# A change to a kernel

A Trainium2 kernel in raw Bass. Each change is traced through the code before it is run; then its result is given, and at the end why.

## The inputs

From the reference program:

~~~python
D_MODEL = 1024
BATCH = 1
SEQ = 512
DEPTH = 1
DEC_BATCH = 8
DEC_SEQ = 8
PAST_LEN = 1024
PAGE_SIZE = 128
N_HEADS = 16
N_KV_HEADS = 2
HEAD_DIM = 64
GROUP = N_HEADS // N_KV_HEADS
WINDOW = 128
ATTN_BLOCK = WINDOW
Q_W = N_HEADS * HEAD_DIM
KV_W = N_KV_HEADS * HEAD_DIM
CONV_DIM = D_MODEL
CONV_WIDTH = 3
IN_SPLITS = (
    Q_W,
    Q_W + KV_W,
    Q_W + 2 * KV_W,
    Q_W + 2 * KV_W + CONV_DIM,
    Q_W + 2 * KV_W + 2 * CONV_DIM,
    Q_W + 2 * KV_W + 3 * CONV_DIM,
    Q_W + 2 * KV_W + 3 * CONV_DIM + D_MODEL,
)
IN_COLS = Q_W + 2 * KV_W + 3 * CONV_DIM + 2 * D_MODEL
N_EXPERTS = 64
TOP_K = 6
N_GROUPS = 8
TOPK_GROUPS = 4
EXPERT_FF = 256
SHARED_FF = 256
ROUTED_SCALE = 2.5
MOE_BLOCK = 128
PLE_DIM = 256
LN_EPS = 1e-5
DN_ALPHA = (2 * DEPTH) ** 0.25
DN_BETA = (8 * DEPTH) ** -0.25
kernel_name = "hybrid_swa_sink_shortconv_moe_deepnorm_step"
~~~

The reference program's inputs, by name, type and shape:

~~~text
x_prompt: float32 [1, 512, 1024]
x_sample: float32 [8, 8, 1024]
p_prompt: float32 [1, 1, 512, 256]
p_sample: float32 [1, 8, 8, 256]
state_win_k: float32 [1, 8, 128, 2, 64]
state_win_v: float32 [1, 8, 128, 2, 64]
state_conv: float32 [1, 8, 2, 1024]
w_in: float32 [1, 1024, 6400]
attn_sinks: float32 [1, 16]
conv_w: float32 [1, 3, 1024]
w_attn_out: float32 [1, 1024, 1024]
w_conv_out: float32 [1, 1024, 1024]
w_o: float32 [1, 1024, 1024]
ln1_g: float32 [1, 1024]
ln1_b: float32 [1, 1024]
w_router: float32 [1, 1024, 64]
router_bias: float32 [1, 64]
w_e_gate: float32 [1, 64, 1024, 256]
w_e_up: float32 [1, 64, 1024, 256]
w_e_down: float32 [1, 64, 256, 1024]
w_s_gate: float32 [1, 1024, 256]
w_s_up: float32 [1, 1024, 256]
w_s_down: float32 [1, 256, 1024]
w_ple_gate: float32 [1, 1024, 1024]
w_ple_proj: float32 [1, 256, 1024]
ln2_g: float32 [1, 1024]
ln2_b: float32 [1, 1024]
~~~

## The kernel

This version passes the check below. Parts that the changes do not touch are left out, as marked.

~~~python
from contextlib import ExitStack
import numpy as np
import concourse.bass as bass
from concourse import mybir
F32 = mybir.dt.float32
F32R = mybir.dt.float32r
BF16 = mybir.dt.bfloat16
I32 = mybir.dt.int32
U32 = mybir.dt.uint32
ALU = mybir.AluOpType
ACT = mybir.ActivationFunctionType
AX = mybir.AxisListType
P = 128
D = 1024
KC = D // P
SEQ, NB_S, S_S = 512, 8, 8
NS = NB_S * S_S
T = SEQ + NS
HALF = T // 2
NT = (T + P - 1) // P
N_HEADS, N_KV, HD = 16, 2, 64
NPAIR_H = N_HEADS // N_KV
WIN = 128
NBLK = SEQ // WIN
KEYS_S = WIN + NS
Q_W, KV_W = N_HEADS * HD, N_KV * HD
PLE = 256
NE, TOPK, NGRP, TOPG = 64, 6, 8, 4
FF = 256
ROUTED_SCALE = 2.5
ALPHA = 2 ** 0.25
LN_EPS = 1e-5
NPE = NE // 2
SLOT = 64
MAXPASS = NPE + T * TOPK // SLOT + 4
BIG = 1e30
PAD_V = 16000.0
COL_K, COL_CB = Q_W, Q_W + 2 * KV_W
COL_CC, COL_CH = COL_CB + D, COL_CB + 2 * D
COL_GA, COL_GC = COL_CB + 3 * D, COL_CB + 4 * D
GW = 256
Q_AT, GA_AT = (1, 2, 4, 6), (3, 5, 7, 8)
G_AO, G_C, G_GC, G_WO, G_END = 9, 13, 25, 33, 37
N_STEP = NBLK * NPAIR_H
N_UNITS = NT * D // GW
NSIG = 2
BUF_OF = (0, 1, 0, 1, 0, 1, 0, 2)
RING = (1, 0, 2)
GATE_SLOT = (1, 0, 0, 0)
TPAIR = 3
LAST_ORDER = (NT - 1, *range(NT - 1))
N_ON_PE = 4
def pack_constants():
    neg = -BIG
    ident = np.eye(P, dtype=np.float32)
    q, k = np.arange(P)[:, None] + P, np.arange(2 * P)[None]
    band = (q - k >= 0) & (q - k < WIN)
    first = band & (k >= P)
    mask_p = np.where(np.stack([first, band], 1), 0.0, neg).astype(np.float32).reshape(P, -1)
    row = np.arange(P)
    s_of = row % S_S
    mask_s = np.full((P, NB_S, KEYS_S), neg, np.float32)
    for b in range(NB_S):
        j = np.arange(WIN)[None]
        mask_s[:, b, :WIN] = np.where(j > s_of[:, None], 0.0, neg)
        for s in range(S_S):
            mask_s[:, b, WIN + b * S_S + s] = np.where(s <= s_of, 0.0, neg)
    sel16 = (np.arange(16)[None] == (row[:, None] // 64) * 8 + (row[:, None] % 64) // 8)
    first_part = np.concatenate([ident, mask_p, mask_s.reshape(P, -1), sel16.astype(np.float32)], 1)
    tri = (row[:, None] < row[None, :]).astype(np.float32)
    iota64 = np.tile(np.arange(64, dtype=np.float32), (P, 1))
    iota128 = np.tile(np.arange(128, dtype=np.float32), (P, 1))
    iota_pass = np.tile(np.arange(MAXPASS, dtype=np.float32), (P, 1))
    side = np.tile((np.arange(NE) % 2 * SLOT).astype(np.float32), (P, 1))
    tok = np.arange(NT)[None, :, None] * P + row[:, None, None]
    val = np.where(tok < T, tok * 8 + np.arange(TOPK)[None, None] + 8, 0).astype(np.float32).reshape(P, -1)
    ones = np.ones((P, P), np.float32)
    second_part = np.concatenate([tri, ones, iota64, iota128, iota_pass, side, val], 1)
    return np.ascontiguousarray(first_part, np.float32), np.ascontiguousarray(second_part, np.float32)
C1_W = P + 2 * 2 * P + NB_S * KEYS_S + 16
C2_W = P + P + 64 + P + MAXPASS + 64 + NT * TOPK
class Step:
    def __init__(self, base, it=0, per=0):
        self.base = base
        self.v = base + it * per
        self.par = base % 2
        self.half = base // 2 + it * (per // 2)
def decoder_step(nc, x_prompt, x_sample, p_prompt, p_sample, win_k, win_v, conv_state, w_in, sinks,
                 conv_w, w_ao, w_co, w_o, ln1_g, ln1_b, w_router, router_bias, w_eg, w_eu, w_ed,
# ... lines 90 to 92 left out
    with ctx:
        base0 = (nc.sbuf_base + 31) // 32 * 32
        def at(name, shape, dt, off):
            return nc.alloc_sbuf_tensor_at(name, shape, dt, offset=base0 + off)
        def sem(name):
            return ctx.enter_context(nc.semaphore(name))
# ... lines 99 to 137 left out
        def sm(name, shape, dt):
            size = {F32: 4, I32: 4, U32: 4, F32R: 4, BF16: 2}[dt] * int(np.prod(shape[1:]))
            t = at(name, shape, dt, small[0])
            small[0] += (size + 31) // 32 * 32
            return t
        ident = sm("ident", [P, P], F32)
# ... lines 144 to 162 left out
        eps = sm("eps", [P, 1], F32)
        mv = sm("mv", [P, NT, 2], F32)
        rstd = sm("rstd", [P, NT], F32)
# ... lines 166 to 172 left out
        stats = at("stats", [P, NT, 4, 6], F32, o_stats)
        proj = ctx.enter_context(nc.psum_tensor("proj", [P, 4, 512], F32))
        att = ctx.enter_context(nc.psum_tensor("att", [P, 4, 512], F32))
        def slot(i):
            return proj[:, 2 * i:2 * i + 2, 0:HALF]
# ... lines 178 to 202 left out
        o_w2, o_w1, o_w0, o_x = 20480, 69632, 118784, 167936
        res = at("res", [P, NT, D], F32, o_a)
# ... lines 205 to 232 left out
        def ppo_of(u):
            j, t = u // NT, u % NT
            return ppo[j // 2][0:ntok(t), t, j % 2 * GW:(j % 2 + 1) * GW]
        NTK = NT * TOPK
# ... lines 237 to 240 left out
        def rsm(name, shape, dt):
            size = {F32: 4, I32: 4, U32: 4, BF16: 2}[dt] * int(np.prod(shape[1:]))
            t = at(name, shape, dt, next_routing[0])
            next_routing[0] += (size + 31) // 32 * 32
            return t
# ... lines 246 to 259 left out
        eidx = rsm("eidx", [P, NT, 8], U32)
        eidx_f = rsm("eidx_f", [P, NT, TOPK], F32)
        xg = at("xg", [P, P, KC], F32, o_x + 32768)
        xt = at("xt", [P, KC, P], F32, o_x + 36864)
        ysb = at("ysb", [P, 2, D], F32, o_x + 16384)
        sg, h_e = (at(n, [P, FF], F32, o_x + 24576 + 1024 * i) for i, n in enumerate(("sg", "h_e")))
        ht_e = at("ht_e", [P, 2, P], F32, o_x + 26624)
        g2b2 = at("g2b2", [P, 2, D], F32, o_x)
        w_exp = [at(f"w_exp{i}", [P, 3, 2, KC * FF], F32, o) for i, o in enumerate((o_w0, o_w1, o_w2))]
        tri_b = rsm("tri_b", [P, P], BF16)
        ones_b = rsm("ones_b", [P, P], BF16)
        base64 = rsm("base64", [P, NPE], F32)
        nmax = rsm("nmax", [P, NPE], F32)
        npass_i = rsm("npass_i", [P, NPE], I32)
        npass_f = rsm("npass_f", [P, NPE], F32)
        cums = [rsm(f"cums{i}", [P, NPE], F32) for i in range(2)]
        slot_j, col_j, code_j = (rsm(n, [P, NTK], F32) for n in ("slot_j", "col_j", "code_j"))
        ssum = rsm("ssum", [P, NT], F32)
        tab_e = rsm("tab_e", [P, MAXPASS], F32)
        tab_i, tab_s = rsm("tab_i", [P, MAXPASS], I32), rsm("tab_s", [P, MAXPASS], I32)
        hot = rsm("hot", [P, NTK, NE], F32)
        assert next_routing[0] <= o_w1 + 32768
        gidx_col = [at(f"gidx_col{i}", [P, 1], U32, o_h + 22528 + 512 + 32 * i) for i in range(2)]
        sidx_col = [at(f"sidx_col{i}", [P, 1], U32, o_h + 22528 + 576 + 32 * i) for i in range(2)]
        x2_d = nc.dram_tensor("x2_rows", [T, D], F32)
        rows_d = nc.dram_tensor("expert_rows", [T * 8 + 1, D], F32)
        part = [at(f"part{t}", [P, TOPK, D], F32, o_w2 + 4 * TOPK * D * t) for t in range(NT)]
        def sum_banks(n):
            return (proj, att)[n // 2 % 2][:, n % 2 * 2:n % 2 * 2 + 2, :]
        def tile_bank(t):
            return proj[:, t, :] if t < 4 else att[:, 0, :]
        def sd_bank(n):
            return att[:, n % 4, :]
        def gate_bank(u):
            return proj[:, 2 + u % 2, 0:GW] if u < NT else att[:, 2 + u % 2, 0:GW]
        def wo_out(t, j):
            c0 = GW if j == 3 else 0
            return tile_bank(t)[0:ntok(t), c0:c0 + GW]
        ld_p, ld_pp, ld_res, ld_rt, ld_ln1, ld_ln2 = (sem(n) for n in ("ld_p", "ld_pp", "ld_res", "ld_rt", "ld_ln1", "ld_ln2"))
        passed = [sem(f"passed{i}") for i in range(5)]
        wo_ready, wo_read = sem("wo_ready"), sem("wo_read")
        p_tr, p_hi, p_lo = sem("p_tr"), sem("p_hi"), sem("p_lo")
        pp_hi_done, pp_lo_done, pp_mm, pp_read = (sem(n) for n in ("pp_hi_done", "pp_lo_done", "pp_mm", "pp_read"))
        sw_in = [sem(f"sw_in{i}") for i in range(3)]
        sw_hi_done, sw_lo_done, sd_lo_done = sem("sw_hi_done"), sem("sw_lo_done"), sem("sd_lo_done")
        lt_mm, lt_ready = sem("lt_mm"), sem("lt_ready")
        std_ready, var_ready, x2_ready, x2_out = (sem(n) for n in ("std_ready", "var_ready", "x2_ready", "x2_out"))
        x2_tr, x2_hi, x2_lo, rw_h, rw_ready = (sem(n) for n in ("x2_tr", "x2_hi", "x2_lo", "rw_h", "rw_ready"))
        rt_ready, sc_ready, sel_ready, rank_ready, rank_read = (sem(n) for n in (
# ... lines 309 to 320 left out
        y_mm, y_a, y_dv = sem("y_mm"), sem("y_a"), sem("y_dv")
        part_in = [sem(f"part_in{t}") for t in range(NT)]
        y_free, all_out, part_sum, part_added = (sem(n) for n in ("y_free", "all_out", "part_sum", "part_added"))
        y_done, y_out = sem("y_done"), sem("y_out")
# ... lines 325 to 327 left out
        QUADS = [(t, c) for t in range(NT) for c in range(2)]
        def at_step(n):
            return n // 8, n % 8 // 2, n // 8 * 2 + n % 2
        def ntok(t):
            return P if t < NT - 1 else NS
        def two(ap):
            return ap.rearrange("p (a n) -> p a n", a=2)
        def row(t, m):
            return t[:, bass.ds(m, 1), :].rearrange("p o n -> p (o n)")
        def halves(g):
            for i in range(2):
                raw, hi, lo = (t[:, g.par, :].rearrange("p (c x n) -> p c x n", c=KC, x=4) for t in (w_raw, w_hi, w_lo))
                yield raw[:, :, i:4:2, :], hi[:, :, 2 * i:2 * i + 2, :], lo[:, :, 2 * i:2 * i + 2, :]
        def split_hi(act, g, used=None, count=None):
            act.wait_ge(w_dma[g.par], (g.half + 1) * 32)
            if used is not None:
                act.wait_ge(used, count)
            elif g.base >= 2:
                act.wait_ge(mm_ready[1], g.v - 1)
            if g.base in Q_AT:
                for raw, hi, _ in halves(g):
                    last = nc.scalar.activation(hi, raw, ACT.Copy)
                last.then_inc(hi_done, 1)
            else:
                nc.scalar.activation(w_hi[:, g.par, :], w_raw[:, g.par, :], ACT.Copy).then_inc(hi_done, 1)
        def split_lo(dve, g):
            dve.wait_ge(hi_done, g.v + 1)
            if g.base in Q_AT:
                for raw, hi, lo in halves(g):
                    last = nc.vector.tensor_tensor(lo, raw, hi.bitcast(F32), ALU.subtract)
                last.then_inc(w_ready, 1)
            else:
                nc.vector.tensor_tensor(w_lo[:, g.par, :], w_raw[:, g.par, :], w_hi[:, g.par, :].bitcast(F32),
                                        ALU.subtract).then_inc(w_ready, 1)
        def past(e, i):
            e.sem_inc(passed[i], 1)
        def pass_counts(e, p):
            return e.value_load(n_pass[0:1, bass.ds(p, 1)], min_val=1, max_val=T // SLOT)
        def half_passes(e):
            return e.value_load(half_all[0:1, 0:1], min_val=NPE // 2, max_val=MAXPASS // 2 - 1)
        @block.sync
        def _(sp):
            def load(g, w, c0):
                src = w[0].rearrange("(c p) n -> p c n", p=P)[:, :, bass.ds(c0, GW)]
                if g.base >= 2:
                    sp.wait_ge(w_ready, g.v - 1)
                    if not isinstance(g.v, int):
                        past(nc.sync, 4)
                sp.dma_start(w_raw[:, g.par, :].rearrange("p (c n) -> p c n", c=KC),
                             src).then_inc(w_dma[g.par], 32)
# ... lines 378 to 428 left out
            for i in range(2):
                sp.wait_ge(mm_ready[i], G_WO)
            sp.dma_start(res[:, 0:NT - 1, :], xp).then_inc(ld_res, 16)
            sp.dma_start(res[0:NS, NT - 1, :], xs).then_inc(ld_res, 16)
            sp.wait_ge(mg_lo, KC)
            sp.dma_start(pp_raw[:, :, :], w_pp[0].rearrange("(c p) n -> p c n", p=P)).then_inc(ld_pp, 16)
# ... lines 435 to 447 left out
            for t in range(NT):
                w = ntok(t)
                sp.wait_ge(x2_ready, t + 1)
                sp.dma_start(x2_d[t * P:t * P + w, :], res[0:w, t, :]).then_inc(x2_out, 16)
            def load_gate(j):
                i = GATE_SLOT[j]
                sp.dma_start(pg_raw[i][:, :].rearrange("p (c n) -> p c n", c=KC),
                             w_pg[0].rearrange("(c p) n -> p c n", p=P)[:, :, j * GW:(j + 1) * GW]).then_inc(pw_in[i], 16)
            def load_part(p, i, n):
                k, e = ((0, 0), (0, 1), (1, 0), (1, 1), (2, 0), (2, 1))[n]
                w, c = ((w_eg, KC), (w_eu, KC), (w_ed, 2))[k]
                src = w[0][bass.ds(p * 2 + e, 1)].rearrange("o (r c) n -> r (o c n)", c=c)
                sp.dma_start(w_exp[i][:, k, e, :], src).then_inc(w_exp_in[n], 16)
            def part_landed(p, n):
                sp.wait_ge(w_exp_in[n], p * 16)
                if not isinstance(p, int):
                    past(nc.sync, 4)
# ... lines 465 to 477 left out
            def next_pair(p, i, before):
                done = sp.value_load(cum_pass[0:1, bass.ds(before, 1)], min_val=1, max_val=MAXPASS - 1)
                for first, freed in ((0, gate_mm), (2, gu_ready), (4, y_mm)):
                    sp.wait_ge(freed, done)
                    past(nc.sync, 4)
                    for n in range(first, first + 2):
                        part_landed(p, n)
                        load_part(p, i, n)
            def landed_and_load(p, parts):
                for n in parts:
                    part_landed(p, n)
                    load_part(p, BUF_OF[p], n)
# ... lines 490 to 497 left out
            load_gate(2)
            for p in range(3, 7):
                next_pair(p, BUF_OF[p], p - 2)
                if p == 4:
                    sp.wait_ge(u_ready, 3 * NT)
                    load_gate(3)
            sp.wait_ge(u_ready, 4 * NT)
            sp.wait_ge(res_done, 1)
            for n in range(6):
                part_landed(7, n)
                load_part(7, BUF_OF[7], n)
            with sp.Fori(0, (NPE - 8) // 3) as it:
                for i in range(3):
                    next_pair(it * 3 + (8 + i), RING[i], it * 3 + (5 + i))
            sp.wait_ge(all_out, 1)
            for t in LAST_ORDER:
                w = ntok(t)
                rows = rows_d[t * P * 8:(t * P + w) * 8, :].rearrange("(p j) n -> p j n", j=8)
                sp.dma_start(part[t][0:w, :, :], rows[:, 0:TOPK, :]).then_inc(part_in[t], 16)
            for n, t in enumerate(LAST_ORDER):
                w = ntok(t)
                sp.wait_ge(y_done, n + 1)
                dst = y_prompt[0, t * P:(t + 1) * P] if t < NT - 1 else y_sample.rearrange("b s n -> (b s) n")
                sp.dma_start(dst, res[0:w, t, :]).then_inc(y_out, 16)
            sp.wait_ge(y_out, NT * 16)
        @block.gpsimd
        def _(pool):
            nc.gpsimd.memset(k_t[:, 0:WIN], 0.0).then_inc(zeroed, 1)
            nc.gpsimd.memset(v_tok[:, 0, :], 0.0).then_inc(zeroed, 1)
            pool.wait_ge(kv_tok_ready, 1)
            pool.dma_start(nk_p[0, 0].rearrange("w g d -> w (g d)"), k_tok[:, 0, :]).then_inc(st_out, 16)
            pool.dma_start(nv_p[0, 0].rearrange("w g d -> w (g d)"), v_tok[:, NT - 1, :]).then_inc(st_out, 16)
            for b in range(NB_S):
                pool.dma_start(nk_s[0, b, WIN - S_S:WIN].rearrange("w g d -> w (g d)"),
                               k_tok[b * S_S:(b + 1) * S_S, 1, :]).then_inc(st_out, 16)
                pool.dma_start(nv_s[0, b, WIN - S_S:WIN].rearrange("w g d -> w (g d)"),
                               v_tok[b * S_S:(b + 1) * S_S, NT, :]).then_inc(st_out, 16)
            pool.wait_ge(cn_out, 1)
            pool.dma_start(nconv_p[0, 0], cn_tok[0:2, :]).then_inc(st_out, 16)
            pool.dma_start(nconv_s[0].rearrange("b j n -> (b j) n"), cn_tok[2:18, :]).then_inc(st_out, 16)
            pool.dma_start(rows_d[T * 8:T * 8 + 1, 0:P], ident[0:1, :]).then_inc(scattered, 16)
            for i in range(2):
                pool.wait_ge(sw_hi_done, i + 1)
                nc.gpsimd.tensor_tensor(sw_lo[i][:, :], sw_raw[i][:, :], sw_hi[i][:, :].bitcast(F32),
                                        ALU.subtract).then_inc(sw_lo_done, 1)
            def ple_product(u):
                o = ppo_of(u)
                w = ntok(u % NT)
                pool.wait_ge(u_sig, u + 1)
                nc.gpsimd.tensor_tensor(o, o, sig_g[0:w, u % NSIG, :], ALU.mult).then_inc(u_mul, 1)
# ... lines 548 to 558 left out
            def gather(k, i, n):
                nc.gpsimd.tensor_copy(gidx_col[i][:, :], tabx[:, bass.ds(k, 1)]).then_inc(idx_ready, 1)
                pool.wait_ge(idx_ready, n)
                past(nc.gpsimd, 3)
                pool.indirect_dma_start(out=xg[:, :, :].rearrange("p q c -> p (q c)"), out_offset=None, in_=x2_d[:, :],
                                        in_offset=bass.IndirectOffsetOnAxis(ap=gidx_col[i][:, 0:1], axis=0),
                                        bounds_check=T - 1, oob_is_err=False).then_inc(gathered, 16)
# ... lines 566 to 594 left out
        def _(act):
            act.dma_start(x_tok[:, 0, :], xp[:, 0, :]).then_inc(ld_xt[0], 16)
            act.dma_start(ident[:, :], const1[:, 0:P]).then_inc(ld_x, 16)
            for t in range(1, NT - 1):
                act.dma_start(x_tok[:, t, :], xp[:, t, :]).then_inc(ld_xt[t], 16)
# ... lines 600 to 613 left out
            def query(j):
                act.wait_ge(mm_ready[0], Q_AT[j] + 1)
                nc.scalar.activation(two(q_t[:, 2 * j, :]), slot(0), ACT.Copy, scale=HD ** -0.5).then_inc(mm_free[0], 1)
            def gate_row(j):
                act.wait_ge(mm_ready[1], GA_AT[j] + 1)
                nc.scalar.activation(two(gate_a[:, 2 * j + 1, :]), slot(1), ACT.Copy).then_inc(mm_free[1], 1)
# ... lines 620 to 656 left out
            nc.scalar.activation(s_s[:, :, :], s_s[:, :, :], ACT.Exp)
            nc.scalar.activation(es_s[:, :], nm_s[:, :], ACT.Exp, bias=sink_s[:, :]).then_inc(s_exp, 1)
            gate_row(3)
            act.wait_ge(s_tr, 1)
# ... lines 661 to 713 left out
            nc.scalar.activation(rw_hi[:, :, :], rw_raw[:, :, :], ACT.Copy).then_inc(rw_h, 1)
            def root(t):
                w = ntok(t)
                nc.scalar.activation(rstd[0:w, t:t + 1], mv[0:w, t, 1:2], ACT.Sqrt, bias=eps[0:w, :]).then_inc(std_ready, 1)
            for t in range(NT):
                act.wait_ge(var_ready, t + 1)
                root(t)
            for t in range(NT):
# ... lines 722 to 736 left out
            def gate_hi(j):
                i = GATE_SLOT[j]
                act.wait_ge(pw_in[i], 16 * max(j, 1))
                nc.scalar.activation(pg_hi[i][:, :], pg_raw[i][:, :], ACT.Copy).then_inc(pw_hi, 1)
# ... lines 741 to 751 left out
            def xt_half(k):
                act.wait_ge(xtr, k + 1)
                nc.scalar.activation(xt[:, 0:4, :].rearrange("p c n -> p (c n)"), proj[:, 0, :], ACT.Copy).then_inc(xt_a, 1)
            def gate_sigmoid(u):
                w = ntok(u % NT)
                act.wait_ge(u_ready, u + 1)
                if u >= NSIG:
                    act.wait_ge(u_mul, u - NSIG + 1)
                nc.scalar.activation(sig_g[0:w, u % NSIG, :], gate_bank(u)[0:w, :], ACT.Sigmoid).then_inc(u_sig, 1)
# ... lines 761 to 769 left out
            def passes(p):
                with act.Fori(0, pass_counts(act, p)):
                    k = act.snap(count, min_val=0, max_val=MAXPASS - 3)
                    side_of = act.snap(odd, min_val=0, max_val=1)
                    act.wait_ge(gate_mm, k + 1)
                    nc.scalar.activation(sg[:, :], att[:, 0, 0:FF], ACT.Sigmoid).then_inc(sg_ready, 1)
                    act.wait_ge(htr, k + 1)
                    nc.scalar.activation(ht_e[:, :, :].rearrange("p c n -> p (c n)"), att[:, 1, 0:FF], ACT.Copy).then_inc(ht_ready, 1)
                    xt_half(k + 1)
                    act.wait_ge(y_mm, k + 1)
                    act.wait_ge(y_free, k + 1)
                    past(nc.scalar, 0)
                    nc.scalar.activation(ysb[:, bass.ds(side_of, 1), 0:512].rearrange("p o n -> p (o n)"), proj[:, 2, :],
                                         ACT.Copy, scale=tabw[:, bass.ds(k, 1)]).then_inc(y_a, 1)
                    act.reg_add(count, count, 1)
                    act.reg_mul(odd, odd, -1)
                    act.reg_add(odd, odd, 1)
            for p in range(5):
                passes(p)
                if p in (1, 3):
                    gate_hi(2 + p // 3)
                if p in (0, 2, 4):
                    for u in range((1 + p // 2) * NT, (2 + p // 2) * NT):
                        gate_sigmoid(u)
            for i, g in enumerate((ln2_g, ln2_b)):
                act.dma_start(g2b2[:, i, :], g[0].partition_broadcast(P)).then_inc(ld_ln2, 16)
            with act.Fori(0, NPE - 5) as it:
                passes(it + 5)
            for n, t in enumerate(LAST_ORDER):
                act.wait_ge(var_ready, NT + n + 1)
                root(t)
        @block.tensor
        def _(pe):
            nc.tensor.sem_inc(u_done, 1)
            nc.tensor.sem_inc(mg_ready, 1)
            def chunk(g, i, c, src_hi, src_lo):
                if c == 0:
                    if i == 0:
                        pe.wait_ge(w_ready, g.v + 1)
                    if g.base >= 1:
                        pe.wait_ge(mm_free[i], g.v)
                for n, (w, x) in enumerate(((w_hi, src_hi), (w_hi, src_lo), (w_lo, src_hi))):
                    lhs = w[:, g.par, :].rearrange("p (c n) -> p c n", c=KC)[:, c, i * P:(i + 1) * P]
                    for a in range(2):
                        last = nc.tensor.matmul(proj[:, 2 * i + a, 0:HALF], lhs, x[:, c, a * HALF:(a + 1) * HALF],
                                                start=(c == 0 and n == 0), stop=(c == KC - 1 and n == 2))
                if c == KC - 1:
                    last.then_inc(mm_ready[i], 1)
                return last
            def group(g, src_hi, src_lo):
                for i in range(2):
                    for c in range(KC):
                        chunk(g, i, c, src_hi, src_lo)
            pe.wait_ge(ld_x, 16)
            for n, (t, c) in enumerate(QUADS):
                pe.wait_ge(ld_xt[t], 16)
                if n >= 4:
                    pe.wait_ge(x_lo, n - 3)
                w = ntok(t)
                for j in range(4):
                    k = 4 * c + j
                    last = nc.tensor.transpose(att[:, n % 4, j * P:j * P + w], x_tok[0:w, t, k * P:(k + 1) * P],
                                               ident[0:w, 0:w])
                last.then_inc(tr_x, 1)
            pe.wait_ge(x_lo, len(QUADS))
# ... lines 835 to 848 left out
            def fill(count):
                for _ in range(count):
                    n, i, c = todo.pop(0)
                    chunk(Step(n), i, c, h_hi, h_lo)
            def weighted(b):
                j, blk, _ = at_step(2 * b)
                pe.wait_ge(pt_read, 2 * b + 2)
                if b:
                    pe.wait_ge(o_lo, b)
                for c in range(2):
                    for e in range(2):
                        r = slice(e * HD, (e + 1) * HD)
                        last = nc.tensor.matmul(att[r, 3, 0:256], v_tok[:, blk + c, r],
                                                p_t[:, c, e, b % 2 * 2:b % 2 * 2 + 2, :].rearrange("p m q -> p (m q)"),
                                                start=(c == 0), stop=(c == 1))
                last.then_inc(pv_ready, 1)
            pe.wait_ge(ld_conv, 32)
            pe.wait_ge(ckt_ready, 1)
            for c in range(KC):
                nc.tensor.transpose(att[:, 2, c * 16:(c + 1) * 16], convraw[:, c * P:(c + 1) * P], ident[0:16, 0:16])
            nc.tensor.transpose(att[:, 2, P:P + 24], cwraw[:, :], ident[0:24, 0:24]).then_inc(tr_conv, 1)
            pe.wait_ge(zeroed, 2)
            pe.wait_ge(kv_tok_ready, 1)
# ... lines 872 to 953 left out
            def tile_products(g, t, x_hi_, x_lo_, out):
                w = ntok(t)
                whi, wlo = (m[:, g.par, :].rearrange("p (c n) -> p c n", c=KC) for m in (w_hi, w_lo))
                for c in range(KC):
                    for n, (x, v) in enumerate(((x_hi_, whi), (x_hi_, wlo), (x_lo_, whi))):
                        last = nc.tensor.matmul(out, x[:, c, t * P:t * P + w], v[:, c, :],
                                                start=(c == 0 and n == 0), stop=(c == KC - 1 and n == 2))
                return last
            def wide_products(whi, wlo, t, half, x_hi_, x_lo_, out):
                w = ntok(t)
                for c in range(2):
                    for n, (x, v) in enumerate(((x_hi_, whi), (x_hi_, wlo), (x_lo_, whi))):
                        last = nc.tensor.matmul(out, x[:, c, t * P:t * P + w], v[:, c, half * 512:(half + 1) * 512],
                                                start=(c == 0 and n == 0), stop=(c == 1 and n == 2))
                return last
# ... lines 969 to 1020 left out
            def logits_by_token():
                pe.wait_ge(lt_ready, 1)
                for t in range(NT):
                    w = ntok(t)
                    last = nc.tensor.transpose(att[0:w, 3, t * NE:(t + 1) * NE], lt[:, t * P:t * P + w], ident[0:NE, 0:NE])
                last.then_inc(rt_ready, 1)
            def shared_half(m, k, cs):
                whi, wlo = (v[k][:, :].rearrange("p (c n) -> p c n", c=KC) for v in (sw_hi, sw_lo))
                for c in cs:
                    for n, (v, x) in enumerate(((whi, xt_hi), (whi, xt_lo), (wlo, xt_hi))):
                        for a in range(2):
                            last = nc.tensor.matmul((proj, att)[m][:, 2 * k + a, 0:HALF], v[:, c, m * P:(m + 1) * P],
                                                    x[:, c, a * HALF:(a + 1) * HALF],
                                                    start=(c == 0 and n == 0), stop=(c == KC - 1 and n == 2))
                return last
# ... lines 1036 to 1052 left out
            def table_products(m):
                pe.wait_ge(tb_ready, m + 1)
                for j in range(TPAIR):
                    n = m * TPAIR + j
                    last = nc.tensor.matmul(proj[:, 1, 0:2 * MAXPASS], tab_a[:, m % 2, j, :],
                                            tab_b[:, m % 2, j, :, :].rearrange("p a n -> p (a n)"),
                                            start=(n == 0), stop=(n == NTK - 1))
                last.then_inc(tb_used, 1)
# ... lines 1061 to 1076 left out
            def turn(k, halves=(0, 1)):
                if 0 in halves:
                    pe.wait_ge(gathered, k * 16 + 16)
                for half in halves:
                    for c in range(4):
                        last = nc.tensor.transpose(proj[:, half, c * P:(c + 1) * P], xg[:, :, half * 4 + c], ident[:, :])
                if 1 in halves:
                    last.then_inc(xtr, 1)
# ... lines 1085 to 1105 left out
            def pair(p, i):
# ... lines 1107 to 1112 left out
                with pe.Fori(0, n_of_pair):
# ... lines 1114 to 1127 left out
                    for c in range(2):
                        last = nc.tensor.transpose(att[:, 1, c * P:(c + 1) * P], h_e[:, c:FF:2], ident[:, :])
                    last.then_inc(htr, 1)
                    turn(k + 1, (1,))
# ... lines 1132 to 1136 left out
                    for c in range(2):
                        for half in range(2):
                            for e in range(2):
                                last = nc.tensor.matmul(proj[e * SLOT:(e + 1) * SLOT, 2 + half, :],
                                                        ht_e[:, c, e * SLOT:(e + 1) * SLOT],
                                                        down[e][:, c, half * 512:(half + 1) * 512],
                                                        start=(c == 0), stop=(c == 1))
                    last.then_inc(y_mm, 1)
                    pe.reg_add(count, count, 1)
            for p in range(8):
                pair(p, BUF_OF[p])
                if p in (0, 2, 4):
                    for u in range((1 + p // 2) * NT, (2 + p // 2) * NT):
                        gate_unit(u)
                    pe.wait_ge(u_sig, (2 + p // 2) * NT)
            with pe.Fori(0, (NPE - 8) // 3) as it:
                for i in range(3):
                    pair(it * 3 + (8 + i), RING[i])
            for n, t in enumerate(LAST_ORDER):
                w = ntok(t)
                pe.wait_ge(part_in[t], 16)
                if n >= 4:
                    pe.wait_ge(part_added, n - 3)
                for half in range(2):
                    for j in range(N_ON_PE):
                        last = nc.tensor.matmul(sum_banks(n)[0:w, half, :], ident[0:w, 0:w],
                                                part[t][0:w, j, half * 512:(half + 1) * 512],
                                                start=(j == 0), stop=(j == N_ON_PE - 1))
                last.then_inc(part_sum, 1)
        @block.vector
        def _(dve):
            for n, (t, c) in enumerate(QUADS):
                dve.wait_ge(x_hi, n + 1)
                w = ntok(t)
                nc.vector.tensor_tensor(h_lo[:, 4 * c:4 * c + 4, t * P:t * P + w],
                                        att[:, n % 4, :].rearrange("p (c n) -> p c n", c=4)[:, :, 0:w],
                                        h_hi[:, 4 * c:4 * c + 4, t * P:t * P + w].bitcast(F32),
                                        ALU.subtract).then_inc(x_lo, 1)
                if n == 7:
                    split_lo(dve, Step(0))
            split_lo(dve, Step(1))
            dve.wait_ge(ld_sink, 32)
            nc.vector.tensor_scalar(nsink16[:, :], sink16[:, :], -1.0, None, ALU.mult)
            nc.vector.tensor_tensor(sel16[:, :], sel16[:, :], sink16[:, :], ALU.mult)
            dve.drain()
            nc.vector.reduce_sum(sink_s[:, :], sel16[:, :], AX.X)
            dve.drain()
            nc.vector.tensor_scalar(nsink_s[:, :], sink_s[:, :], -1.0, None, ALU.mult)
            dve.drain()
            dve.wait_ge(mm_ready[1], 1)
            nc.vector.tensor_copy(two(v_t[:, :]), slot(1)).then_inc(mm_free[1], 1)
            def query(j):
                dve.wait_ge(mm_ready[1], Q_AT[j] + 1)
                nc.vector.tensor_scalar(two(q_t[:, 2 * j + 1, :]), slot(1), HD ** -0.5, None, ALU.mult).then_inc(mm_free[1], 1)
                dve.wait_ge(mm_free[0], Q_AT[j] + 1)
                dve.drain()
                last = nc.vector.tensor_copy(
                    q_smp[:, :, :].rearrange("p b (m s) -> p b m s", s=S_S)[:, :, 2 * j:2 * j + 2, :],
                    q_t[:, 2 * j:2 * j + 2, SEQ:T].rearrange("p m (b s) -> p b m s", b=NB_S))
                if j == 3:
                    last.then_inc(qs_ready, 1)
            def gate_row(j):
                dve.wait_ge(mm_ready[0], GA_AT[j] + 1)
                nc.vector.tensor_copy(two(gate_a[:, 2 * j, :]), slot(0)).then_inc(mm_free[0], 1)
# ... lines 1201 to 1211 left out
            for n in range(N_STEP + 4):
                if n < N_STEP:
# ... lines 1214 to 1225 left out
                    dve.drain()
                    nc.vector.tensor_tensor(ds[:, r, :], nm[:, r, :], sink16[:, pair:16:8], ALU.add).then_inc(nm_ready, 1)
                if 24 <= n < N_STEP:
                    b = n - 24
                    dve.wait_ge(sl_ready, b + 1)
                    nc.vector.tensor_tensor(s_s[:, b, :], att[:, b % 2, 256:256 + KEYS_S], mask_s[:, b, :],
                                            ALU.add).then_inc(sl_read, 1)
                if 1 <= n <= N_STEP:
                    r = (n - 1) % 2
# ... lines 1235 to 1243 left out
                if n == N_STEP:
# ... lines 1245 to 1248 left out
                    nc.vector.tensor_tensor(s_s[:, :, :], s_s[:, :, :],
                                            nm_s[:, :].unsqueeze(2).to_broadcast([P, NB_S, KEYS_S]), ALU.add).then_inc(s_sub, 1)
                if n < 24 and n % 4 == 2:
                    split_lo(dve, Step(3 + n // 4))
# ... lines 1253 to 1347 left out
            with dve.Fori(0, 4) as it:
                split_lo(dve, Step(G_GC + 1, it, 2))
                split_lo(dve, Step(G_GC + 2, it, 2))
                for i in range(2):
# ... lines 1352 to 1354 left out
                    dve.drain()
                    nc.vector.tensor_tensor(prod[i][:, :], prod[i][:, :], row(gate_a, it * 2 + i), ALU.add).then_inc(mg_ready, 1)
                for i in range(2):
                    dve.wait_ge(mg_hi, it * 2 + i + 1)
# ... lines 1359 to 1366 left out
            dve.wait_ge(ld_res, 32)
            def normalise(t, gb):
                w = ntok(t)
                nc.vector.reciprocal(rstd[0:w, t:t + 1], rstd[0:w, t:t + 1])
                dve.drain()
                nc.vector.scalar_tensor_tensor(res[0:w, t, :], res[0:w, t, :], mv[0:w, t, 0:1], gb[0:w, 0, :],
                                               ALU.subtract, ALU.mult)
                dve.drain()
                return nc.vector.scalar_tensor_tensor(res[0:w, t, :], res[0:w, t, :], rstd[0:w, t:t + 1], gb[0:w, 1, :],
                                                      ALU.mult, ALU.add)
            def transposed_low(t):
                w = ntok(t)
                for c in range(2):
                    n = 2 * t + c
                    dve.wait_ge(x2_hi, n + 1)
                    nc.vector.tensor_tensor(xt_lo[:, 4 * c:4 * c + 4, t * P:t * P + w],
                                            proj[:, n % 4, :].rearrange("p (c n) -> p c n", c=4)[:, :, 0:w],
                                            xt_hi[:, 4 * c:4 * c + 4, t * P:t * P + w].bitcast(F32),
                                            ALU.subtract).then_inc(x2_lo, 1)
            for j in range(2):
# ... lines 1387 to 1391 left out
                for t in range(NT):
                    w = ntok(t)
                    r = res[0:w, t, j * GW:(j + 1) * GW]
                    dve.wait_ge(wo_ready, j * NT + t + 2)
                    nc.vector.scalar_tensor_tensor(r, r, ALPHA, wo_out(t, j), ALU.mult, ALU.add).then_inc(wo_read, 1)
                    dve.drain()
                    nc.vector.bn_stats(stats[0:w, t, j, :], r)
# ... lines 1399 to 1403 left out
            for t in range(NT):
                w = ntok(t)
                r = res[0:w, t, 2 * GW:4 * GW]
                dve.wait_ge(wo_ready, 2 * NT + t + 2)
                nc.vector.scalar_tensor_tensor(r, r, ALPHA, tile_bank(t)[0:w, :], ALU.mult, ALU.add).then_inc(wo_read, 1)
                dve.drain()
                for j in range(2, 4):
                    nc.vector.bn_stats(stats[0:w, t, j, :], res[0:w, t, j * GW:(j + 1) * GW])
                dve.drain()
                nc.vector.bn_aggr(mv[0:w, t, :], stats[0:w, t, :, :]).then_inc(var_ready, 1)
                if t >= 1:
                    dve.wait_ge(std_ready, t)
                    normalise(t - 1, g1b1).then_inc(x2_ready, 1)
            dve.wait_ge(std_ready, NT)
            normalise(NT - 1, g1b1).then_inc(x2_ready, 1)
            for t in range(NT):
                transposed_low(t)
            def gate_lo(j):
                i = GATE_SLOT[j]
                dve.wait_ge(pw_hi, j + 1)
                nc.vector.tensor_tensor(pg_lo[i][:, :], pg_raw[i][:, :], pg_hi[i][:, :].bitcast(F32),
                                        ALU.subtract).then_inc(pw_lo_dve, 1)
# ... lines 1426 to 1480 left out
            def shared_act(m):
                dve.wait_ge(ss_ready, m + 1)
                ps = (proj, att)[m]
                nc.vector.tensor_tensor(two(hs_f[:, m, :]), ps[:, 0:2, 0:HALF], two(hs_f[:, m, :]), ALU.mult)
                dve.drain()
                nc.vector.tensor_tensor(two(hs_f[:, m, :]), ps[:, 2:4, 0:HALF], two(hs_f[:, m, :]), ALU.mult).then_inc(hs_ready, 1)
            def pick(dst, per_expert):
                for t in range(NT):
                    js = slice(t * TOPK, (t + 1) * TOPK)
                    nc.vector.tensor_tensor(picked[:, js, :], hot[:, js, :],
                                            per_expert[:, t, :].unsqueeze(1).to_broadcast([P, TOPK, NE]), ALU.mult)
                dve.drain()
                nc.vector.reduce_sum(dst, picked[:, :, :], AX.X)
                dve.drain()
# ... lines 1495 to 1594 left out
            for n, (t, c) in enumerate(QUADS):
                w = ntok(t)
                r = res[0:w, t, c * 512:(c + 1) * 512]
                dve.wait_ge(sd_ready, n + 1)
                nc.vector.scalar_tensor_tensor(r, r, ALPHA, sd_bank(n)[0:w, :], ALU.mult, ALU.add).then_inc(sd_read, 1)
            def xt_half(k):
                dve.wait_ge(xtr, k + 1)
                nc.vector.tensor_copy(xt[:, 4:8, :].rearrange("p c n -> p (c n)"), proj[:, 1, :]).then_inc(xt_d, 1)
# ... lines 1603 to 1611 left out
            def passes(p):
                with dve.Fori(0, pass_counts(dve, p)):
                    k = dve.snap(count, min_val=0, max_val=MAXPASS - 3)
                    side_of = dve.snap(odd, min_val=0, max_val=1)
                    dve.wait_ge(sg_ready, k + 1)
                    nc.vector.tensor_tensor(sg[:, :], sg[:, :], att[:, 0, 0:FF], ALU.mult)
                    dve.drain()
                    dve.wait_ge(gu_ready, k + 1)
                    past(nc.vector, 2)
                    nc.vector.tensor_tensor(h_e[:, :], sg[:, :], att[:, 2, 0:FF], ALU.mult).then_inc(h_ready, 1)
                    xt_half(k + 1)
                    dve.wait_ge(y_mm, k + 1)
                    dve.wait_ge(y_free, k + 1)
                    past(nc.vector, 2)
                    nc.vector.tensor_scalar(ysb[:, bass.ds(side_of, 1), 512:D].rearrange("p o n -> p (o n)"), proj[:, 3, :],
                                            tabw[:, bass.ds(k, 1)], None, ALU.mult).then_inc(y_dv, 1)
                    dve.reg_add(count, count, 1)
                    dve.reg_mul(odd, odd, -1)
                    dve.reg_add(odd, odd, 1)
            def ple_add(u):
                j, t = u // NT, u % NT
                w = ntok(t)
                r = res[0:w, t, j * GW:(j + 1) * GW]
                dve.wait_ge(u_sig, u + 1)
                nc.vector.tensor_tensor(ppo_of(u), ppo_of(u), sig_g[0:w, u % NSIG, :], ALU.mult).then_inc(u_mul, 1)
                dve.drain()
                return nc.vector.tensor_tensor(r, r, ppo_of(u), ALU.add)
            for p in range(5):
                passes(p)
                if p in (1, 3):
                    gate_lo(2 + p // 3)
                if p in (0, 2, 4):
                    for u in range((1 + p // 2) * NT, (2 + p // 2) * NT):
                        last = ple_add(u)
                if p == 0:
                    last.then_inc(ppo_added, 1)
            last.then_inc(res_done, 1)
            with dve.Fori(0, NPE - 5) as it:
                passes(it + 5)
            dve.wait_ge(ld_ln2, 32)
            for n in range(NT + 1):
                if n < NT:
                    t = LAST_ORDER[n]
                    w = ntok(t)
                    dve.wait_ge(part_in[t], 16)
                    for j in range(N_ON_PE, TOPK):
                        nc.vector.tensor_tensor(res[0:w, t, :], res[0:w, t, :], part[t][0:w, j, :], ALU.add)
                        dve.drain()
                    dve.wait_ge(part_sum, n + 1)
                    r = res[0:w, t, :].rearrange("p (a n) -> p a n", a=2)
                    nc.vector.tensor_tensor(r, r, sum_banks(n)[0:w, :, :], ALU.add).then_inc(part_added, 1)
                    dve.drain()
                    for c in range(2):
                        nc.vector.bn_stats(stats[0:w, t, c, :], res[0:w, t, c * 512:(c + 1) * 512])
                    dve.drain()
                    nc.vector.bn_aggr(mv[0:w, t, :], stats[0:w, t, 0:2, :]).then_inc(var_ready, 1)
                if n >= 1:
                    dve.wait_ge(std_ready, NT + n)
                    normalise(LAST_ORDER[n - 1], g2b2).then_inc(y_done, 1)
_INS = ["x_prompt", "x_sample", "p_prompt", "p_sample", "state_win_k", "state_win_v", "state_conv", "w_in", "attn_sinks",
        "conv_w", "w_attn_out", "w_conv_out", "w_o", "ln1_g", "ln1_b", "w_router", "router_bias", "w_e_gate", "w_e_up",
        "w_e_down", "w_s_gate", "w_s_up", "w_s_down", "w_ple_gate", "w_ple_proj", "ln2_g", "ln2_b"]
_OUTS = [(1, SEQ, D), (NB_S, S_S, D), (1, 1, WIN, N_KV, HD), (1, 1, WIN, N_KV, HD), (1, 1, 2, D),
         (1, NB_S, WIN, N_KV, HD), (1, NB_S, WIN, N_KV, HD), (1, NB_S, 2, D)]
def kernel(**inputs):
    import concourse.bacc as bacc
    from concourse.bass_utils import run_bass_kernel_spmd
    nc = bacc.Bacc("TRN2", target_bir_lowering=False, num_devices=1)
    arrays, args = {}, []
    data = [(name, np.ascontiguousarray(inputs[name])) for name in _INS]
    data += list(zip(("const1", "const2"), pack_constants()))
    for name, a in data:
        arrays[f"in_{name}_dram"] = a
        args.append(nc.dram_tensor(f"in_{name}_dram", a.shape, mybir.dt.from_np(a.dtype), kind="ExternalInput").ap())
    for i, shape in enumerate(_OUTS):
        args.append(nc.dram_tensor(f"out_{i}_dram", shape, F32, kind="ExternalOutput").ap())
    decoder_step(nc, *args)
    r = run_bass_kernel_spmd(nc, [arrays], core_ids=[0])
    return tuple(r.results[0][f"out_{i}_dram"] for i in range(len(_OUTS)))
~~~

## The check

Each version is built for the chip and then run in the instruction-level simulator with its race detector on. The run must end, and the outputs must be finite and agree with the reference within bounds. A version can fail by a data race, a semaphore race, a deadlock, NaN or inf, wrong values, a read of memory that it has not written, or a refusal by the build. The simulator fills memory that was never written with NaN and refuses most reads of bytes that still belong to an earlier tile. The race detector takes semaphore waits and drains, with what follows from them, as order. Queue order serves between TensorE's matmuls and transposes, except in the row-tile case below; on another engine it does not order a compute instruction's write after an earlier compute instruction's read, whatever the distance. It also counts as data races, when nothing orders them, two engines on one PSUM bank and 32-partition quadrant, reads included; two matmuls from different row tiles of one tiling mode into one bank and quadrant; and two Pool instructions in which different Q7 cores both read or both write the same 16 partitions, the cores being counted from each operand's start partition. A wait on an engine's compute instruction covers its earlier compute instructions. Most reads of SBUF or PSUM bytes last written under another tensor's name are refused, padding included.

## Change 1, to the kernel above

~~~diff
--- before.py
+++ after.py
@@ -49,7 +49,7 @@
 GATE_SLOT = (1, 0, 0, 0)
 TPAIR = 3
 LAST_ORDER = (NT - 1, *range(NT - 1))
-N_ON_PE = 4
+N_ON_PE = (2, 4, 4, 4, 3)
 def pack_constants():
     neg = -BIG
     ident = np.eye(P, dtype=np.float32)
@@ -283,7 +283,10 @@
         sidx_col = [at(f"sidx_col{i}", [P, 1], U32, o_h + 22528 + 576 + 32 * i) for i in range(2)]
         x2_d = nc.dram_tensor("x2_rows", [T, D], F32)
         rows_d = nc.dram_tensor("expert_rows", [T * 8 + 1, D], F32)
-        part = [at(f"part{t}", [P, TOPK, D], F32, o_w2 + 4 * TOPK * D * t) for t in range(NT)]
+        part = [at(f"part{t}", [P, TOPK // 2, 2 * D + 8], F32, o_w2 + 4 * TOPK // 2 * (2 * D + 8) * t) for t in range(NT)]
+        def part_row(t, j, half=None):
+            c0 = j % 2 * D + (half or 0) * 512
+            return part[t][0:ntok(t), j // 2, c0:c0 + (D if half is None else 512)]
         def sum_banks(n):
             return (proj, att)[n // 2 % 2][:, n % 2 * 2:n % 2 * 2 + 2, :]
         def tile_bank(t):
@@ -513,7 +516,8 @@
             for t in LAST_ORDER:
                 w = ntok(t)
                 rows = rows_d[t * P * 8:(t * P + w) * 8, :].rearrange("(p j) n -> p j n", j=8)
-                sp.dma_start(part[t][0:w, :, :], rows[:, 0:TOPK, :]).then_inc(part_in[t], 16)
+                sp.dma_start(part[t][0:w, :, 0:2 * D],
+                             rows[:, 0:TOPK, :].rearrange("p (i j) n -> p i (j n)", j=2)).then_inc(part_in[t], 16)
             for n, t in enumerate(LAST_ORDER):
                 w = ntok(t)
                 sp.wait_ge(y_done, n + 1)
@@ -796,8 +800,12 @@
             with act.Fori(0, NPE - 5) as it:
                 passes(it + 5)
             for n, t in enumerate(LAST_ORDER):
+                w = ntok(t)
                 act.wait_ge(var_ready, NT + n + 1)
-                root(t)
+                nc.scalar.activation(part_row(t, 0), res[0:w, t, :], ACT.Square, bias=mv[0:w, t, 0:1],
+                                     accum_out=mv[0:w, t, 1:2])
+                nc.scalar.activation(rstd[0:w, t:t + 1], mv[0:w, t, 1:2], ACT.Sqrt, bias=eps[0:w, :],
+                                     scale=1.0 / D).then_inc(std_ready, 1)
         @block.tensor
         def _(pe):
             nc.tensor.sem_inc(u_done, 1)
@@ -1158,10 +1166,9 @@
                 if n >= 4:
                     pe.wait_ge(part_added, n - 3)
                 for half in range(2):
-                    for j in range(N_ON_PE):
-                        last = nc.tensor.matmul(sum_banks(n)[0:w, half, :], ident[0:w, 0:w],
-                                                part[t][0:w, j, half * 512:(half + 1) * 512],
-                                                start=(j == 0), stop=(j == N_ON_PE - 1))
+                    for j in range(N_ON_PE[n]):
+                        last = nc.tensor.matmul(sum_banks(n)[0:w, half, :], ident[0:w, 0:w], part_row(t, j, half),
+                                                start=(j == 0), stop=(j == N_ON_PE[n] - 1))
                 last.then_inc(part_sum, 1)
         @block.vector
         def _(dve):
@@ -1649,25 +1656,39 @@
             with dve.Fori(0, NPE - 5) as it:
                 passes(it + 5)
             dve.wait_ge(ld_ln2, 32)
-            for n in range(NT + 1):
-                if n < NT:
-                    t = LAST_ORDER[n]
-                    w = ntok(t)
-                    dve.wait_ge(part_in[t], 16)
-                    for j in range(N_ON_PE, TOPK):
-                        nc.vector.tensor_tensor(res[0:w, t, :], res[0:w, t, :], part[t][0:w, j, :], ALU.add)
-                        dve.drain()
-                    dve.wait_ge(part_sum, n + 1)
-                    r = res[0:w, t, :].rearrange("p (a n) -> p a n", a=2)
-                    nc.vector.tensor_tensor(r, r, sum_banks(n)[0:w, :, :], ALU.add).then_inc(part_added, 1)
+            def add_rows(n):
+                t = LAST_ORDER[n]
+                r = res[0:ntok(t), t, :]
+                dve.wait_ge(part_in[t], 16)
+                for j in range(N_ON_PE[n], TOPK):
+                    nc.vector.tensor_tensor(r, r, part_row(t, j), ALU.add)
                     dve.drain()
-                    for c in range(2):
-                        nc.vector.bn_stats(stats[0:w, t, c, :], res[0:w, t, c * 512:(c + 1) * 512])
-                    dve.drain()
-                    nc.vector.bn_aggr(mv[0:w, t, :], stats[0:w, t, 0:2, :]).then_inc(var_ready, 1)
-                if n >= 1:
-                    dve.wait_ge(std_ready, NT + n)
-                    normalise(LAST_ORDER[n - 1], g2b2).then_inc(y_done, 1)
+            def add_sum(n):
+                t = LAST_ORDER[n]
+                w = ntok(t)
+                r = res[0:w, t, :]
+                dve.wait_ge(part_sum, n + 1)
+                nc.vector.tensor_tensor_reduce(r, r, sum_banks(n)[0:w, :, :].rearrange("p a n -> p (a n)"), 1.0, 0.0,
+                                               ALU.add, ALU.add, mv[0:w, t, 0:1]).then_inc(part_added, 1)
+                dve.drain()
+                nc.vector.tensor_scalar(mv[0:w, t, 0:1], mv[0:w, t, 0:1], -1.0 / D, None, ALU.mult).then_inc(var_ready, 1)
+            def last_norm(n):
+                t = LAST_ORDER[n]
+                w = ntok(t)
+                r = res[0:w, t, :]
+                dve.wait_ge(std_ready, NT + n + 1)
+                nc.vector.reciprocal(rstd[0:w, t:t + 1], rstd[0:w, t:t + 1])
+                nc.vector.scalar_tensor_tensor(r, r, mv[0:w, t, 0:1], g2b2[0:w, 0, :], ALU.add, ALU.mult)
+                dve.drain()
+                nc.vector.scalar_tensor_tensor(r, r, rstd[0:w, t:t + 1], g2b2[0:w, 1, :], ALU.mult, ALU.add).then_inc(y_done, 1)
+            add_rows(0)
+            for n in range(NT):
+                if n + 1 < NT:
+                    add_rows(n + 1)
+                add_sum(n)
+                if n:
+                    last_norm(n - 1)
+            last_norm(NT - 1)
 _INS = ["x_prompt", "x_sample", "p_prompt", "p_sample", "state_win_k", "state_win_v", "state_conv", "w_in", "attn_sinks",
         "conv_w", "w_attn_out", "w_conv_out", "w_o", "ln1_g", "ln1_b", "w_router", "router_bias", "w_e_gate", "w_e_up",
         "w_e_down", "w_s_gate", "w_s_up", "w_s_down", "w_ple_gate", "w_ple_proj", "ln2_g", "ln2_b"]
~~~

### Trace

**Step 1. The hunks, in order.**
- `N_ON_PE` goes from 4 to `(2, 4, 4, 4, 3)`, indexed by position in `LAST_ORDER`.
- `part[t]` becomes `[P, 3, 2056]` F32, with stride `4 * TOPK // 2 * 2056` bytes from `o_w2`. `part_row(t, j, half)` is new.
- SP: the load of `part[t]` writes `[0:w, :, 0:2048]` from a regrouped `rows`, with `part_in[t]` as before.
- ACT tail: `root(t)` gives way to a Square with `accum_out=mv[..., 1:2]` and junk output in `part_row(t, 0)`, then a Sqrt into `rstd` with `scale=1.0 / D`, incrementing `std_ready`.
- PE tail: the number of identity matmuls depends on `n`, and the operand comes from `part_row`.
- DVE tail: `add_rows`, `add_sum`, `last_norm`. bn_stats, bn_aggr and their drains go. Touched: `res`, `mv`, `rstd`, `part_sum`, `part_added`, `var_ready`, `std_ready`, `y_done`.

**Step 2. Does the new `part` layout fit?** The precedence gives 4*6//2 = 12, and 12*2056 = 24672 bytes per tile. The tensor needs 3*2056*4 = 24672, so tiles abut. `part[4]` runs from 20480 + 98688 = 119168 to 143840. The old end was 143360. The buffers `o_w2`, `o_w1`, `o_w0` cover 20480 to 167936, so the extra 480 bytes lie in `w_exp[0]`, at its byte 24576 and up, inside the `k=1, e=1` part. `g2b2` starts at 167936 and is not touched. The load still follows `sp.wait_ge(all_out, 1)`. The producer of `all_out` is left out, but the old layout already overwrote that same `w_exp[0]` part's lower bytes under the same wait. The layout closes.

**Step 3. DMA shapes and unwritten bytes.** `rows[:, 0:6, :]` has steps 8192, 1024 and 1. `(j n)` merges because the step of j is 1024 and n counts 1024. That gives `[w, 3, 2048]` on both sides. Row j lands at index `j // 2`, column `j % 2 * 1024`. `part_row(t, 5)` reads index 2, columns 1024 to 2047. `part_row(t, 3, 1)` reads index 1, columns 1536 to 2047. The pad columns 2048 to 2055 are never read. For t = 4, w = 64 and every access stays within 64 rows.

**Step 4. Are all six rows added once?** For n=0 PE takes j 0,1 and DVE 2..5. For n=1..3 PE takes 0..3 and DVE 4,5. For n=4 PE takes 0..2 and DVE 3..5. The `start` and `stop` flags use the same `N_ON_PE[n]`, so each group opens and closes. Each half of the sum has its own bank.

**Step 5. PSUM banks.** The pairs are proj 0-1, proj 2-3, att 0-1, att 2-3, and proj 0-1 again at n=4. PE waits there for `part_added >= 1`, which `add_sum(0)` raises on the instruction that reads the banks. Flattening `[w, 2, 512]` into 1024 is contiguous across two neighbouring banks. One PSUM input and one SBUF input are legal on VectorE.

**Step 6. Can the semaphores deadlock?** DVE order is rows(0), rows(1), sum(0), rows(2), sum(1), norm(0), and so on. sum(0) needs `part_sum >= 1`. PE needs only `part_in[4]` for it. ACT for n=0 waits for `var_ready >= 6`, raised by the scaling in sum(0). norm(0) waits for `std_ready >= 6`, raised by that Sqrt. A middle trip: norm(2) follows sum(3) and needs 8, which ACT gives after `var_ready` 8 from sum(2). The last trip: norm(4) needs 10, and sum(4) has already raised `var_ready` to 10. SP waits for `y_done` 1 to 5. There is no cycle.

**Step 7. DVE dependences.** Each add in `add_rows` is followed by `dve.drain()`. In `add_sum` the reduce writes `r` and `mv[..., 0:1]`, a drain follows, and only then does `tensor_scalar` rescale `mv`. In `last_norm` the reciprocal writes `rstd`, and the next instruction reads `mv` and `r`, not `rstd`. The drain precedes both the second use of `r` and the use of `rstd`. No dependent DVE pair is left open. The value is -sum/1024, so adding it subtracts the mean, in Square and in the normalisation alike.

**Step 8. Does Square's junk output clobber anything live?** `part_row(t, 0)` is row 0, read by PE only, since every DVE range starts at 2 or more. The matmuls precede `part_sum`, DVE waits for that, and ACT waits for DVE's `var_ready`. The write is ordered. `g2b2` and `res` are elsewhere. Square reads `res` after the drain and the increment. `last_norm` rewrites `res` only after `std_ready`, and a wait on ACT's Sqrt covers the earlier Square.

**Step 9. The two ACT instructions against each other.** The first ends in `accum_out=mv[0:w, t, 1:2]`. The very next is `nc.scalar.activation(rstd[0:w, t:t + 1], mv[0:w, t, 1:2], ACT.Sqrt, ...)`. It reads the 4 bytes per partition that the first has just written. What orders them? Square has no `.then_inc`, no `act.wait_ge` stands between, and there is no drain. For n=0, t=4: wait `var_ready >= 6`, Square writes `mv[0:64, 4, 1]`, Sqrt reads `mv[0:64, 4, 1]`. The same holds for t=0 at n=1 and on to t=3.

The removed version had its variance from DVE's bn_aggr, with `var_ready` between producer and `root(t)`, so the wait that covered this read now covers only the mean. The Trainium skill's VectorE page states that same-engine read-after-write is unsafe without a semaphore, and names a ScalarE accumulator output used by the next op as measured stale. There it served as `scale`; here it is the main input, but the missing order is the same. Under the check, queue order between compute instructions serves only between TensorE's matmuls and transposes, except in the row-tile case. This pair is an unordered write and read of one SBUF location.

**Step 10. Remaining places.** The argument order of `tensor_tensor_reduce` is not settled by the printed lines: two inputs, scale 1.0, scalar 0.0, add and add, accumulator. It reads consistently as r + sum with a running total. The variance is the sum of squares times 1/1024, plus eps, under the root, which matches layer normalisation. Earlier readers of `mv` in the first normalisation are behind DVE drains and the `std_ready` waits.

**Step 11. Weighing.** Layout, row split, banks, semaphore counts and DVE drains hold. The Square to Sqrt pair on ACT has no wait or drain over `mv[..., 1:2]`, and it occurs on every schedule, five times. A build refusal over `tensor_tensor_reduce` is only a possibility. The forecast is a data race reported at the first Sqrt of the tail.

Verdict before the run: it fails with a data race (chance of passing: 5 in 100).

### Result

The version failed with a data race.

~~~text
RaceCondition: Single-core race (core 0)
READ(mv_110) without proper synchronization with prior op WRITE(mv_110) which is Activation instruction #480, but this READ is only synchronized with Activation instructions through #479.
Prior Instruction I-1955 : ACT Activation wait:S[var_ready]>=6 out=[dt.float32@part4_210_set:[[6168, 64], [1, 1024]], dt.float32@mv_110_set+9:[[10, 64], [1, 1]]] in=[dt.float32@res_120_set+4096:[[5120, 64], [1, 1024]], dt.float32@mv_110_set+8:[[10, 64], [1, 1]], 1, 0] func=ActivationFunctionType.Square 
Current Instruction I-1956 : ACT Activation out=[dt.float32@rstd_111_set+4:[[5, 64], [1, 1]]] in=[dt.float32@mv_110_set+9:[[10, 64], [1, 1]], dt.float32@eps_109_set:[[1, 64], [1, 1]], 0.0009765625, 0] func=ActivationFunctionType.Sqrt  update:S[std_ready]++1
~~~

## Trying a fix

Step 9 found this fault: I-1955, Activation #480, is Square writing `mv_110_set+9`, which is `mv[0:64, 4, 1]` at n=0. I-1956, the Sqrt, reads it with order only through #479. A drain between them supplies the missing order at all five turns.

~~~diff
--- before.py
+++ after.py
@@ -805,4 +805,5 @@
                 nc.scalar.activation(part_row(t, 0), res[0:w, t, :], ACT.Square, bias=mv[0:w, t, 0:1],
                                      accum_out=mv[0:w, t, 1:2])
+                act.drain()
                 nc.scalar.activation(rstd[0:w, t:t + 1], mv[0:w, t, 1:2], ACT.Sqrt, bias=eps[0:w, :],
                                      scale=1.0 / D).then_inc(std_ready, 1)
~~~

`act.drain()` finishes Square and its accumulator output before Sqrt reads `mv`, inside the loop, so every tile is covered. No semaphore count or byte of layout changes. What remains is whatever the first race hid: the meaning of the `tensor_tensor_reduce` arguments, or the 480 bytes by which `part[4]` reaches further into `w_exp[0]`. The load of `part[4]` follows the wait for `all_out`, so a pass is likely. Chance of passing: 88 in 100.

The patched version passed the check.

The run confirms that the drain closes the race, and the values agree; the patched version was not run on a chip. The patch cures the fault. All other lines of the change stay. The forecast's worry about `tensor_tensor_reduce` did not come true in the simulator. Its reliance on the wait for `all_out` rests on a producer that is left out.

## Why change 1 failed

The deciding rule is the check's: semaphore waits and drains count as order, while queue order between compute instructions serves only between TensorE's matmuls and transposes, except in the row-tile case. In the passing kernel DVE's `bn_aggr` wrote the variance and raised `var_ready`, for which ACT waited before `root(t)`.

A chip would probably be harmed as well (not run). The Trainium skill's VectorE page reports, measured on trn2, a ScalarE accumulator output that the next op read stale as its `scale` with no semaphore between. Here it is the main input, so the harm is inferred.

The trace in hindsight. The trace's forecast was right, and step 9 decided it.

Step 2 is false in "the old layout already overwrote that same `w_exp[0]` part's lower bytes". The old end, 143360, is byte 24576 of `w_exp[0]`, exactly where the `k=1, e=1` part begins. The old layout covered only the three parts below it, and the new one enters this part by 480 bytes.

Step 2 also rested on the left-out producer of `all_out`, and step 10 on a reading of the `tensor_tensor_reduce` arguments. The patched version keeps both and passes the check, so the simulator accepts the layout, the build accepts the instruction, and the values agree.

To carry over. When a value comes to be written by the same engine that reads it, as when a statistic moves from VectorE to a ScalarE `accum_out`, look for a drain or semaphore wait between the writing instruction and the reading one, since the old cross-engine wait no longer covers that value. Under the check, queue order between compute instructions serves in their place only between TensorE's matmuls and transposes, except in the row-tile case.
